# A change to a kernel

A Trainium2 kernel in Tile. Each change is traced through the code before it is run; then its result is given, and at the end why.

## The inputs

From the reference program:

~~~python
D_MODEL = 1024
BATCH = 1
SEQ = 256
DEPTH = 1
HEAD_DIM = 64
GRID_W = 64
NA_HEADS = 8
NA_WIN_ROWS = 8
NA_WIN_COLS = 16
NA_QCOL_BLOCK = 16
NA_KCOL_BLOCK = NA_QCOL_BLOCK + NA_WIN_COLS
DIL_CONFIGS = ((128, 1), (512, 4), (2048, 16))
DIL_HEADS_PER_GROUP = 4
DIL_N_GROUPS = len(DIL_CONFIGS)
DIL_QBLOCK = 64
ROT_DIM = HEAD_DIM // 4
ROPE_THETA = 500000.0
NA_WIDTH = NA_HEADS * HEAD_DIM
DIL_WIDTH = DIL_N_GROUPS * DIL_HEADS_PER_GROUP * HEAD_DIM
DIL_OUT_WIDTH = DIL_HEADS_PER_GROUP * HEAD_DIM
IN_WIDTH = 3 * NA_WIDTH + 3 * DIL_WIDTH + 2 * D_MODEL
PEER_HEADS = 8
PEER_NKEYS = 128
PEER_NEXPERTS = PEER_NKEYS * PEER_NKEYS
PEER_QDIM = 256
PEER_TOPK = 16
PEER_CHUNK = 256
PLE_DIM = 256
RMS_EPS = 1e-6
N_META = 16
EPS = 1e-6
SB_HEADS = 8
SB_HEAD_DIM = D_MODEL // 16
SB_WIDTH = SB_HEADS * SB_HEAD_DIM
SB_BLOCK = 128
GLA_HEADS = 4
GLA_DV = D_MODEL // 8
GLA_DK = GLA_DV // 2
GLA_WIDTH = GLA_HEADS * GLA_DV
GLA_KW = GLA_HEADS * GLA_DK
GLA_GATE_RANK = 16
def setup_inputs(seed=0):
    out = dict(first_inputs(seed))
    for name, value in second_inputs(seed + 1).items():
        if name != "x":
            out[name + "_2"] = value
    return out
def setup_inputs(seed=0):
    import zlib
    import numpy as np
    out = dict(_drawn_inputs(seed))
    spreads = {}
    factors = {'qk_norm_dil': 2.736,
     'norm_ple': 3.172,
     'b_gate_up_2': 2.716,
     'sb_norm_g_2': 9.507,
     'gla_norm_g_2': 16.177,
     'norm2_g_2': 9.083,
     'norm_f_g_2': 8.279}
    for name, (base, spread) in spreads.items():
        noise = np.random.default_rng([zlib.crc32(name.encode()), seed]).standard_normal(out[name].shape)
        drawn = base * np.exp(spread * noise) if base else spread * noise
        out[name] = jnp.asarray(drawn.astype(out[name].dtype))
    for name, factor in factors.items():
        out[name] = (out[name] * factor).astype(out[name].dtype)
    return out
~~~

## The kernel

This version passes the check below. Parts that the changes do not touch are left out, as marked.

~~~python
from contextlib import ExitStack
import numpy as np
import concourse.bass as bass
import concourse.tile as tile
from concourse import mybir
F32 = mybir.dt.float32
F32R = mybir.dt.float32r
F16 = mybir.dt.float16
BF16 = mybir.dt.bfloat16
U32 = mybir.dt.uint32
AF = mybir.ActivationFunctionType
OP = mybir.AluOpType
AX = mybir.AxisListType
NEG = -1.0e30
EPS = 1e-6
TILES = 2
META = 16
LEVELS = 7
GSCALE = 2.0 ** 15
CST = {}
def _columns():
    off, table = 0, {}
    for name, n in (("ident", 128), ("norm_mix", 8), ("norm_ffn", 8), ("norm_ple", 8), ("norm1", 8),
                    ("norm2", 8), ("norm_o", 8), ("b_gate", 2), ("na_q", 1), ("na_k", 1), ("dil_q", 64),
                    ("dil_k", 64), ("cos", 16), ("sin", 16), ("vmask", 8), ("kmask", 32)):
# ... lines 26 to 35 left out
def mixed(lists):
    return [step for steps in zip(*lists) for step in steps]
def _arrays(a):
    f = np.float32
    def col(g):
        return np.ascontiguousarray(np.asarray(g, f).reshape(-1, 128).T)
    def bcast(g):
        return np.ascontiguousarray(np.broadcast_to(np.asarray(g, f).reshape(1, -1), (128, g.size)))
    def moving(w, nk=4, width=256):
        k, n = w.shape
        w = np.asarray(w, f).reshape(k // (128 * nk), nk, 128, n // width, width)
        return np.ascontiguousarray(w.transpose(3, 0, 2, 1, 4)).reshape(-1, 128, 1024)
# ... lines 48 to 94 left out
    def put(dst, name, v):
        s, e = COLS[name]
        dst[:, s:e] = np.asarray(v, f).reshape(128, e - s)
    put(cst, "ident", np.eye(128))
    for name, src in (("norm_mix", "norm_mix"), ("norm_ffn", "norm_ffn"), ("norm_ple", "norm_ple"),
                      ("norm1", "norm1_g_2"), ("norm2", "norm2_g_2")):
        put(cst, name, col(a[src]))
    put(cst, "norm_o", np.concatenate([col(a["sb_norm_g_2"]), col(a["gla_norm_g_2"])], axis=1))
# ... lines 103 to 116 left out
    after = p[:, None] >= p[None, :]
# ... lines 118 to 123 left out
    before = p[:, None] < p[None, :]
# ... lines 125 to 130 left out
        half = 1 << i
        same = p[:, None] // (2 * half) == p[None, :] // (2 * half)
        lev[:, i] = same & (p[:, None] % (2 * half) < half) & (p[None, :] % (2 * half) >= half)
    lev[:, LEVELS] = np.eye(128)
    put(cst2, "gla", lev)
    o["cst2"] = cst2
    return o
def both(parts, k, s=slice(None)):
    t = parts[k // 4]
    return t[:, 0, k % 4, s], t[:, 1, k % 4, s]
class Kernel:
    RAW, AHEAD = 4, 2
    def __init__(self, tc, d, out):
        self.tc, self.nc, self.d, self.out = tc, tc.nc, d, out
        self.tasks, self.done, self.late, self.unsquared = [], set(), False, []
        self.extra = lambda: None
        self.other_table = True
    def c(self, name):
        s, e = COLS[name]
        return self.cst[:, s:e]
    def bank(self):
        return self.ps.tile([128, 512], F32, tag="bank", name="bank")
    def start(self, gen):
        self.tasks.append(gen)
    def tick(self):
        for g in list(self.tasks):
            if next(g, self) is self:
                self.tasks.remove(g)
        self.extra()
        self.second_parts()
    def until(self, *names):
        while not all(n in self.done for n in names):
            self.tick()
    def drain(self):
        while self.tasks:
            self.tick()
    def launch(self, gens, every, *needs):
        while not all(n in self.done for n in needs):
            yield
        for g in gens:
            self.start(g)
            for _ in range(every):
                yield
    def log_exp(self):
        if self.other_table:
            self.nc.scalar.preload_act_table_set("natural_log_exp_and_others")
        self.other_table = False
    def curve(self, out, src, func, **kw):
        self.nc.scalar.activation(out, src, func, **kw)
        self.other_table = True
    def stream(self, units):
        self.units, self.raws, self.parts, self.pending = units, [], {}, []
        self.n_load = self.n_split = self.n_used = 0
    def load_ahead(self):
        while self.n_load < min(self.n_split - len(self.pending) + self.RAW, len(self.units)):
            t = self.stream_pool.tile([128, 1024], F32, tag="raw", name="raw", bufs=self.RAW)
            self.nc.sync.dma_start(t, self.units[self.n_load])
            self.raws.append(t)
            self.n_load += 1
    def split_ahead(self, upto):
        while self.n_split < min(upto, len(self.units)):
            self.second_parts()
            self.load_ahead()
            raw = self.raws[self.n_split]
            parts = [self.stream_pool.tile([128, 1024], F32R, tag=n, name=n, bufs=self.AHEAD + 1)
                     for n in ("hi", "lo")]
            self.nc.scalar.activation(parts[0], raw, AF.Copy)
            self.parts[self.n_split] = parts
            self.pending.append((raw, *parts))
            self.raws[self.n_split] = None
            self.n_split += 1
    def second_parts(self):
        while self.pending:
            raw, hi, lo = self.pending.pop()
            self.nc.vector.tensor_tensor(lo, raw, hi.bitcast(F32), op=OP.subtract)
            self.load_ahead()
    def unit(self, k, ahead=AHEAD):
        i = self.n_used
        self.second_parts()
        self.split_ahead(i + 1 + ahead)
        self.n_used += 1
        return tuple(t.rearrange("p (k n) -> p k n", k=k) for t in self.parts.pop(i))
    def split(self, hi, lo, src):
        self.nc.scalar.activation(hi, src, AF.Copy)
        self.nc.vector.tensor_tensor(lo, src, hi.bitcast(F32), op=OP.subtract)
    def mm3(self, out, l, r, start, stop):
        mm = self.nc.tensor.matmul
        mm(out, l[0], r[0], start=start, stop=False)
        mm(out, l[0], r[1], start=False, stop=False)
        mm(out, l[1], r[0], start=False, stop=stop)
    def refined(self, y, v):
        nc = self.nc
        t = self.small.tile(list(v.shape), F32, tag=f"newton{v.free_size()}", name="newton")
        nc.vector.tensor_tensor(t, y, y, op=OP.mult)
        nc.vector.tensor_tensor(t, t, v, op=OP.mult)
        nc.vector.tensor_scalar(t, t, -0.5, 1.5, op0=OP.mult, op1=OP.add)
        nc.vector.tensor_tensor(y, y, t, op=OP.mult)
    def rsqrt(self, v, y):
        self.nc.scalar.activation(y, v, AF.Ln)
        self.nc.scalar.activation(y, y, AF.Exp, scale=-0.5)
    def squares(self, tt, half):
        junk = self.work.tile([128, 512], BF16, tag="junk", name="junk", bufs=1)
        self.nc.scalar.activation(junk, self.x[:, tt, 512 * half:512 * (half + 1)], AF.Square,
                                  accum_out=self.ss[:, half, tt:tt + 1])
    def scales(self, tts=slice(0, TILES)):
        nc = self.nc
        self.all_squares()
        self.log_exp()
        yield
        v, y = self.v[:, tts], self.y[:, tts]
        nc.vector.tensor_tensor(v, self.ss[:, 0, tts], self.ss[:, 1, tts], op=OP.add)
        nc.vector.tensor_scalar(v, v, 1.0 / 1024, EPS, op0=OP.mult, op1=OP.add)
        self.rsqrt(v, y)
        yield
        self.refined(y, v)
        self.done.add("y")
    def all_squares(self):
        while self.unsquared:
            self.squares(*self.unsquared.pop(0))
    def start_scales(self):
        self.done -= {"y", "spread"}
        self.start(self.scales())
    def spread_scales(self, dst):
        nc = self.nc
        while "y" not in self.done:
            yield
        diag = self.work.tile([128, 4, 128], F32, tag="row4", name="diag", bufs=2)[:, :TILES]
        for tt in range(TILES):
            nc.vector.tensor_scalar(diag[:, tt], self.c("ident"), self.y[:, tt:tt + 1], None, op0=OP.mult)
        yield
        b = self.bank()[:, :256]
        nc.tensor.matmul(b, self.ones, diag.rearrange("p i t -> p (i t)"), start=True, stop=True)
        yield
        nc.scalar.activation(dst, b, AF.Copy)
        self.done.add("spread")
    def pool(self, name, side=None):
        return self.tc.alloc_tile_pool(name=name, bufs=1, side=side, reuse_waits="tile")
    def turn(self, jobs, gain, parts):
        nc = self.nc
        banks = [self.chunks_t(h, half) for h, half, _ in jobs]
        yield
        scaled = []
        for (h, half, cols), b in zip(jobs, banks):
            t = self.work.tile([128, 4, 128], F32, tag="row4", name="turned", bufs=2)[:, :, :b.shape[2]]
            self.gained(t, b, gain, half)
            scaled.append(t)
        for (h, half, cols), t in zip(jobs, scaled):
            nc.scalar.activation(parts[half][:, 0, :, cols], t, AF.Copy)
        yield
        for (h, half, cols), t in zip(jobs, scaled):
            self.second(parts, half, cols, t)
    def chunks_t(self, h, half):
        rows = h.shape[0]
        b = self.bank().rearrange("p (c t) -> p c t", c=4)[:, :, :rows]
        for k in range(4):
            c = 128 * (4 * half + k)
            self.nc.tensor.transpose(b[:, k], h[:, c:c + 128], self.c("ident")[:rows, :rows])
        return b
    def gained(self, dst, b, gain, half):
        self.nc.vector.tensor_tensor(dst, b, gain[:, 4 * half:4 * half + 4, None].to_broadcast(list(b.shape)),
                                     op=OP.mult)
    def second(self, parts, half, cols, src):
        self.nc.vector.tensor_tensor(parts[half][:, 1, :, cols], src, parts[half][:, 0, :, cols].bitcast(F32),
                                     op=OP.subtract)
    def aim(self, gain, parts, off=0):
        self.target = (gain, parts, off)
    def turn_x(self, half):
        gain, parts, off = self.target
        return self.turn([(self.x[:, tt], half, slice(off + 128 * tt, off + 128 * (tt + 1)))
                          for tt in range(TILES)], gain, parts)
    def turn_last(self):
        for _ in self.turn_x(1):
            pass
    def project_n(self, ht, off, banks, extra=None):
        for u in range(2):
            w = self.unit(4)
            for i in range(len(banks)):
                for k in range(4):
                    kk = 4 * u + k
                    if i < TILES:
                        s = slice(off + 128 * i, off + 128 * (i + 1))
                        l = both(ht, kk, s)
                    else:
                        l = both(extra, kk)
                    self.mm3(banks[i], l, (w[0][:, k], w[1][:, k]), kk == 0, kk == 7)
            self.tick()
    def project_t(self, ht, out):
        w = self.unit(8)
        for k in range(8):
            self.mm3(out, (w[0][:, k], w[1][:, k]), both(ht, k), k == 0, k == 7)
        self.tick()
    def begin_t(self, ht, outs):
        w = [self.unit(8, self.AHEAD - 1 - i) for i in range(2)]
        for ks in (range(4), range(4, 8)):
            for (hi, lo), out in zip(w, outs):
                for k in ks:
                    self.mm3(out, (hi[:, k], lo[:, k]), both(ht, k), k == 0, k == 7)
                if self.late:
                    self.turn_last()
                    self.late = False
            self.tick()
        self.split_ahead(self.n_used + self.AHEAD)
    def evacuated(self, dst, src, func=AF.Copy, scale=1.0, name=None):
        self.nc.scalar.activation(dst, src, func, scale=scale)
        self.done.add(name)
        return
        yield
    def add_to_x(self, tt, half, src):
        xs = self.x[:, tt, 512 * half:512 * (half + 1)]
        self.nc.vector.tensor_tensor(xs, xs, src, op=OP.add)
        self.unsquared.append((tt, half))
    def turned(self, half):
        yield
        yield from self.turn_x(half)
        yield
        self.all_squares()
    def out_project(self, m):
        for half in range(2):
            banks = [self.bank() for _ in range(TILES)]
            for j in range(2):
                self.project_n(m, 0, [b[:, 256 * j:256 * (j + 1)] for b in banks])
            for tt in range(TILES):
                self.add_to_x(tt, half, banks[tt])
            if half == 0:
                self.start(self.turned(half))
        self.drain()
        self.late = True
    def first_mixer(self):
        nc, small = self.nc, self.small
        ident = self.c("ident")
        pool = self.pool("mix1")
        gate = pool.tile([128, 16, 256], F32, name="gate")
        oh = pool.tile([128, 6, 256], F32R, name="oh")
        ol = pool.tile([128, 6, 256], F32R, name="ol")
        spread = pool.tile([128, 256], F32, name="spread")
        lasting, pool = pool, self.pool("attend")
        work = pool
        bias = pool.tile([128, 8, 2, 256], F32, name="bias")
        dmask = pool.tile([128, 2, 768], F32, name="dmask")
        na = [pool.tile([128, 4, 256], F32, name=f"na{i}") for i in range(2)]
        dil = [pool.tile([128, 6, 256], F32, name=f"dil{i}") for i in range(2)]
        vna = pool.tile([128, 2, 8, 128], F32, name="vna")
        vdil = pool.tile([128, 2, 12, 128], F32, name="vdil")
        gqk = pool.tile([128, 1], F32, name="gqk")
        nc.gpsimd.memset(vna, 0.0)
        nc.gpsimd.memset(vdil, 0.0)
        ht = self.ht
        self.start_scales()
        self.start(self.spread_scales(spread))
        def load_masks():
            for h in range(8):
                nc.scalar.dma_start(bias[:, h].rearrange("p q k -> p (q k)"), self.d["na_bias"][:, 512 * h:512 * (h + 1)])
                yield
            nc.scalar.dma_start(dmask.rearrange("p q k -> p (q k)"), self.d["dil_mask"])
        self.start(load_masks())
        nc.vector.scalar_tensor_tensor(gqk, self.c("na_q"), 0.125, self.c("na_k"), op0=OP.mult, op1=OP.mult)
        def heads(banks, kind, parts, name):
            xn = work.tile([128, 2, 8, 64], F32, tag="xn", name="xn", bufs=2)
            sq = work.tile([128, 2, 8, 64], F32, tag="sq", name="sq", bufs=1)
            v = small.tile([128, 2, 8], F32, tag="hv", name="hv")
            y = small.tile([128, 2, 8], F32, tag="hy", name="hy")
            while "y" not in self.done:
                yield
            for tt in range(TILES):
                b8 = banks[tt].rearrange("p (h d) -> p h d", d=64)
                y1 = self.y[:, tt:tt + 1]
                nc.scalar.activation(sq[:, tt], b8, AF.Square, scale=y1)
                nc.vector.tensor_scalar(xn[:, tt], b8, y1, None, op0=OP.mult)
            yield
            nc.vector.tensor_reduce(v, sq, AX.X, OP.add)
            nc.vector.tensor_scalar(v, v, 1.0 / 64, EPS, op0=OP.mult, op1=OP.add)
            yield
            self.rsqrt(v, y)
            yield
            self.refined(y, v)
            for tt in range(TILES):
                nc.vector.tensor_tensor(xn[:, tt], xn[:, tt], y[:, tt, :, None].to_broadcast([128, 8, 64]),
                                        op=OP.mult)
            if kind == "dil":
                yield
                for tt in range(TILES):
                    ab = work.tile([128, 2, 8, 16], F32, tag="rot", name="rot", bufs=2)
# ... lines 413 to 440 left out
        def values(banks, dst, n, name):
            for tt in range(TILES):
                v = banks[tt][:, :64 * n].rearrange("p (h d) -> p h d", d=64)
                for r in range(2):
                    nc.scalar.activation(dst[:, tt, r:n:2, 64 * r:64 * (r + 1)], v[:, r:n:2], AF.Copy,
                                         scale=self.y[:, tt:tt + 1])
            self.done.add(name)
            return
            yield
        def scaled(s, den):
            for qt in range(2):
                nc.vector.tensor_scalar(s[:, qt], s[:, qt], den[:, qt:qt + 1], None, op0=OP.mult)
        outs = {}
        def na_head(h):
# ... lines 455 to 461 left out
            s = work.tile([128, 2, 256], F32, tag="s", name="s", bufs=2)
            m = small.tile([128, 2], F32, tag="m", name="m")
            den = small.tile([128, 2], F32, tag="den", name="den")
# ... lines 465 to 481 left out
            pt = work.tile([128, 2, 256], F32, tag="pt", name="pt", bufs=3)
# ... lines 483 to 493 left out
        def dil_head(hh):
# ... lines 495 to 503 left out
            s = work.tile([128, 2, 768], F32, tag="sd", name="sd", bufs=2)
            m = small.tile([128, 2, 2], F32, tag="md", name="md")
            den = small.tile([128, 2], F32, tag="den", name="den")
# ... lines 507 to 520 left out
            for step in range(5):
                yield
                if 1 <= step < 4:
                    pts[step - 1] = work.tile([128, 2, 256], F32, tag="pt", name="pt", bufs=3)
# ... lines 525 to 548 left out
        def gated(nb, b):
            nc.vector.tensor_tensor(gate[:, nb], b, spread, op=OP.mult)
            self.done.add(f"gate{nb}")
            return
            yield
        def attention():
            yield from self.launch([na_head(h) for h in range(8)], 2, "qa", "ka", "va")
            yield from self.launch([dil_head(h) for h in range(4)], 3, "qd", "kd", "qkd", "vd", "vd2")
        self.start(attention())
        for item in plan:
# ... lines 559 to 574 left out
        def weighed_na(u, b):
            g = gate[:, 2 * u:2 * u + 2]
            nc.vector.tensor_tensor(g, g, b, op=OP.mult)
            return
            yield
        def weighed_dil(n0, b):
            gd = gate[:, 8 + n0:10 + n0]
            nc.vector.tensor_tensor(gd, gd, b, op=OP.mult)
            nc.vector.tensor_tensor(gd, gd, gate[:, n0:n0 + 2], op=OP.add)
            half, at = divmod(n0, 4)
            self.split(merged[half][:, 0, at:at + 2], merged[half][:, 1, at:at + 2], gd)
            return
            yield
# ... lines 588 to 599 left out
        merged = [pool.tile([128, 2, 4, 256], F32R, name=f"m{i}") for i in range(2)]
# ... lines 601 to 616 left out
    BY_SCALAR = 2
    FILL_Q, FILL_U, QUIET = 1.4, 1.2, 2
    GROUPS_BY = 122
    def peer(self, gain, keys, sides_apart, aim, prefetch):
        nc, work = self.nc, self.work
        ident = self.c("ident")
        pool = self.pool("peer")
        ga = pool.tile([128, 128, 256], F32, name="ga")
        flat = ga.rearrange("p b t -> p (b t)")
        side = self.pool("picked", "right")
        i1t, i2t = [side.tile([128, 256], F32, name=f"i{i}t") for i in (1, 2)]
        pack = side.tile([128, 256, 2], F16, name="pack")
        top = [flat.shape[1]]
        def scratch(n):
            top[0] -= n
            return flat[:, top[0]:top[0] + n]
        self.log_exp()
        kt = scratch(keys.shape[1])
        nc.scalar.dma_start(kt, keys)
        ht = self.ht
        rows = flat[:, 2048:4096].rearrange("p (i d) -> p i d", i=2)
        turned = flat[:, 4096:6144].rearrange("p (g c t) -> p g c t", g=4, c=4)
        def rescaled():
            while "y" not in self.done:
# ... lines 641 to 646 left out
            for half in range(2):
                banks = [self.chunks_t(rows[:, tt], half) for tt in range(TILES)]
                yield
                for tt in range(TILES):
                    self.gained(turned[:, 2 * half + tt], banks[tt], gain, half)
            self.done.add("rows")
        def replaced():
            jobs = [(half, slice(128 * tt, 128 * (tt + 1)), turned[:, 2 * half + tt])
                    for half in range(2) for tt in range(TILES)]
            for half, cols, t in jobs:
                nc.scalar.activation(ht[half][:, 0, :, cols], t, AF.Copy)
                self.second(ht, half, cols, t)
# ... lines 659 to 663 left out
        def run(budget):
            while fill and budget > 0:
                cost, fn = fill.pop(0)
                fn()
                budget -= cost
# ... lines 669 to 715 left out
        def group(g):
            o2 = side.tile([128, 4, 128], F16, tag="o2", name="o2", bufs=2)
            o1 = work.tile([128, 4, 128], F32, tag="row4", name="o1", bufs=2)
            n = self.BY_SCALAR
            if n:
                away = side.tile([128, n, 128], F16, tag="away", name="away", bufs=1)
# ... lines 722 to 746 left out
        def activated(pair, b):
            s = slice(2 * pair, 2 * pair + 2)
            t0 = 4 * state["groups"]
            if t0 < 256:
                self.curve(ga[:, s, t0:], b[:, :, t0:], AF.Gelu)
            if t0:
                self.curve(b[:, :, :t0], b[:, :, :t0], AF.Gelu)
                nc.vector.tensor_tensor(ga[:, s, :t0], ga[:, s, :t0], b[:, :, :t0], op=OP.mult)
            state["blocks"] = 2 * pair + 2
            return
            yield
# ... lines 758 to 784 left out
        def weigh(i, at=0, n=4):
            a = weights[i] = self.ht[i % 2]
            self.split(a[:, 0, at:at + n], a[:, 1, at:at + n], ga[:, 4 * i + at:4 * i + at + n])
        def add_rows(blk, v, tt, halves):
            i, j = divmod(blk, 4)
            s = slice(128 * tt, 128 * (tt + 1))
            for ai, vi in ((0, 0), (0, 1), (1, 0)):
                for n in halves:
                    nc.tensor.matmul(acc[tt][n], weights[i][:, ai, j, s], v[vi][:, n],
                                     start=blk == 0 and ai == 0 and vi == 0, stop=blk == 127 and ai == 1)
        for at in range(4):
# ... lines 796 to 815 left out
        for at, (tt, n) in enumerate(order):
# ... lines 817 to 829 left out
    def top_k(self, score, scratch, i1t, i2t, pack):
# ... lines 831 to 844 left out
        def best(dst, idx, src):
            return [
                (0.2, lambda: nc.vector.max(dst[:, 0:8], src)),
                (0.2, lambda: nc.vector.max_index(idx[:, 0:8], dst[:, 0:8], src)),
                (0.2, lambda: nc.vector.match_replace(src, dst[:, 0:8], src, low)),
                (0.2, lambda: nc.vector.max(dst[:, 8:16], src)),
                (0.2, lambda: nc.vector.max_index(idx[:, 8:16], dst[:, 8:16], src)),
            ]
        def listed(tt, j):
            return best(v[:, tt, j], ix[:, tt, j], score[:, tt, j])
        def sums(tt, part):
            v2 = v[:, tt].rearrange("p (h s) k -> p h s k", s=2)
            a, nb, c = ((slice(0, 3), 16, slice(0, 48)), (slice(3, 16), 4, slice(48, 100)))[part]
            na = a.stop - a.start
            nc.vector.tensor_tensor(cand[:, tt, :, c].rearrange("p h (a b) -> p h a b", a=na),
                                    v2[:, :, 0, a, None].to_broadcast([128, 8, na, nb]),
                                    v2[:, :, 1, None, 0:nb].to_broadcast([128, 8, na, nb]), op=OP.add)
        def places(tt, side):
            src = ix[:, tt].rearrange("p (h s) k -> p h s k", s=2)[:, :, side, :, None]
            nc.scalar.activation(spread[:, tt, side], src.to_broadcast([128, 8, 16, 16]), AF.Copy)
        def unpacked():
            nc.vector.tensor_copy(t, pos)
            nc.vector.tensor_scalar(flag, t, 47.5, None, op0=OP.is_gt)
            for i, (op, n) in enumerate(((OP.logical_shift_right, 4), (OP.bitwise_and, 15),
                                         (OP.logical_shift_right, 2), (OP.bitwise_and, 3))):
                nc.vector.tensor_scalar(ints[i], pos, n, None, op0=op)
        def places_of(side):
            less = (9.0, 0.0)[side]
            nc.vector.scalar_tensor_tensor(t, ints[2 + side], less, ints[side], op0=OP.subtract, op1=OP.subtract)
            nc.vector.tensor_tensor(t, t, flag, op=OP.mult)
            nc.vector.tensor_tensor(ab[side], t, ints[side], op=OP.add)
        def found(tt, side):
            w = ab[side].rearrange("p (t h k) -> p t h k", t=2, h=8)[:, tt, :, None, :].to_broadcast([128, 8, 16, 16])
            io = self.iota16[:, None].to_broadcast([128, 8, 16, 16])
            nc.vector.tensor_tensor(eq[side], w, io, op=OP.is_equal)
        def taken(tt, side):
            nc.vector.tensor_tensor(eq[side], eq[side], spread[:, tt, side], op=OP.mult)
        def added(tt, side):
            e = eq[side]
            for n in (8, 4, 2):
                nc.vector.tensor_tensor(e[:, :, 0:n], e[:, :, 0:n], e[:, :, n:2 * n], op=OP.add)
            nc.vector.tensor_tensor(chosen[side].rearrange("p (t h k) -> p t h k", t=2, h=8)[:, tt],
                                    e[:, :, 0], e[:, :, 1], op=OP.add)
        def exps():
            g = chosen[2].rearrange("p (t h k) -> p t h k", t=2, h=8)
            nc.vector.tensor_tensor(g, sc, sc[:, :, :, 0:1].to_broadcast([128, 2, 8, 16]), op=OP.subtract)
            self.log_exp()
            for tt in range(TILES):
                nc.scalar.activation(g[:, tt], g[:, tt], AF.Exp, scale=self.y[:, tt:tt + 1])
        def gates():
            g = chosen[2].rearrange("p (j k) -> p j k", k=16)
            den = self.small.tile([128, 16], F32, tag="gden", name="gden")
            nc.vector.tensor_reduce(den, g, AX.X, OP.add)
            nc.vector.reciprocal(den, den)
            nc.vector.tensor_tensor(g, g, den[:, :, None].to_broadcast([128, 16, 16]), op=OP.mult)
        def turning():
            yield
            banks = []
            for tt in range(TILES):
                b = self.bank().rearrange("p (j t) -> p j t", j=4)
                for j in range(3):
                    nc.tensor.transpose(b[:, j], chosen[j][:, 128 * tt:128 * (tt + 1)], self.c("ident"))
                banks.append(b)
            yield
            for tt, b in enumerate(banks):
                ts = slice(128 * tt, 128 * (tt + 1))
                nc.scalar.activation(i1t[:, ts], b[:, 0], AF.Copy)
                nc.scalar.activation(i2t[:, ts], b[:, 1], AF.Copy)
                nc.scalar.activation(pack[:, ts, 1], b[:, 2], AF.Copy, scale=GSCALE)
                nc.vector.scalar_tensor_tensor(pack[:, ts, 0], b[:, 2], GSCALE, pack[:, ts, 1],
                                               op0=OP.mult, op1=OP.subtract)
            self.done.add("chosen")
        def selected():
            every = [(tt, side) for side in range(2) for tt in range(TILES)]
            ops = [(0.6, lambda tt=tt, part=part: sums(tt, part)) for part, tt in every]
            for h in range(0, 8, 2):
                ops.extend(mixed([best(sc[:, tt, h + k], pos.rearrange("p (t h k) -> p t h k", t=2, h=8)[:, tt, h + k],
                                       cand[:, tt, h + k]) for tt in range(TILES) for k in range(2)]))
                ops.append((0.0, lambda i=h // 2: places(*every[i])))
            ops += [(0.3, exps), (1.4, unpacked), (0.8, lambda: places_of(0)), (0.8, lambda: places_of(1)), (0.8, gates)]
            for tt, side in every:
                ops += [(1.2, lambda tt=tt, side=side, step=step: step(tt, side)) for step in (found, taken, added)]
            ops.append((0.1, lambda: self.start(turning())))
            return ops
        return listed, selected
    def ready_side(self):
        self.side = self.pool("side", "right")
        self.p_parts = [self.side.tile([128, 2, 256], F32R, name=n) for n in ("ph", "pl")]
        pt = self.work.tile([128, 4, 128], F32, tag="row4", name="ptr", bufs=2)
        self.nc.scalar.dma_start(pt.rearrange("p k t -> p (k t)"), self.d["pT"])
        yield
        pt = pt.rearrange("p (k a) t -> p k (a t)", k=2)
        self.split(*self.p_parts, pt)
    def side_input(self):
        nc = self.nc
        ht = self.ht
        self.lasting = self.pool("mixer")
        pool = self.pool("gated")
        ph, pl = self.p_parts
        pw = pool.tile([128, 2, 1024], F32, name="pw")
        self.start_scales()
        self.start(self.ready_mixer(pool))
        for u in range(2):
            w = self.unit(2)
            for tt in range(TILES):
                b = self.bank()
                s = slice(128 * tt, 128 * (tt + 1))
                for k in range(2):
                    self.mm3(b, (ph[:, k, s], pl[:, k, s]), (w[0][:, k], w[1][:, k]), k == 0, k == 1)
                if u == 0 and tt == 1 and self.late:
                    self.start(self.turn_x(1))
                    self.late = False
                self.tick()
                self.start(self.evacuated(pw[:, tt, 512 * u:512 * (u + 1)], b))
        self.until("y")
        self.aim(self.c("norm1"), self.mixer_x, META)
        def gated(half, banks):
            s = slice(512 * half, 512 * (half + 1))
            for tt in range(TILES):
                g = pool.tile([128, 512], F32, tag="sg", name="sg", bufs=2)
                self.curve(g, banks[tt], AF.Sigmoid, scale=self.y[:, tt:tt + 1])
                nc.vector.tensor_tensor(banks[tt], g, pw[:, tt, s], op=OP.mult)
                self.add_to_x(tt, half, banks[tt])
        for half in range(2):
            banks = [self.bank() for _ in range(TILES)]
            for j in range(2):
                self.project_n(ht, 0, [b[:, 256 * j:256 * (j + 1)] for b in banks])
            gated(half, banks)
            if half == 0:
                self.start(self.turned(half))
        self.drain()
        self.late = True
        pool.release()
        self.side.release()
    def ready_mixer(self, passing):
        nc, pool = self.nc, self.lasting
        self.mixer_x = [pool.tile([128, 2, 4, 272], F32R, name=f"mx{i}") for i in range(2)]
        c2 = pool.tile([128, N_CST2], F32, name="c2")
        rc = {}
        for name in ("tri", "metatri", "sel", "ones", "neg"):
            s, e = COLS[name]
            rc[name] = pool.tile([128, e - s], F32R, name="r_" + name)
        rc["ident"] = pool.tile([128, 128], F32R, name="rident")
        w_up = pool.tile([META, 256], F32, name="w_up")
        mss = pool.tile([META, 2], F32, name="mss")
        meta = passing.tile([META, 1024], F32, name="meta")
        mrow = passing.tile([META, 1024], F32, name="mrow")
        nc.scalar.dma_start(meta, self.d["meta"])
        nc.scalar.dma_start(c2, self.d["cst2"])
        nc.scalar.dma_start(w_up, self.d["w_up"])
        def k2(name):
            s, e = COLS[name]
            return c2[:, s:e]
        self.mixer = (rc, k2, w_up)
        yield
        yield
        nc.scalar.activation(mrow, meta, AF.Square, accum_out=mss[:, 0:1])
        nc.vector.tensor_scalar(mss[:, 0:1], mss[:, 0:1], 1.0 / 1024, EPS, op0=OP.mult, op1=OP.add)
        self.rsqrt(mss[:, 0:1], mss[:, 1:2])
        yield
        self.refined(mss[:, 1:2], mss[:, 0:1])
        nc.vector.tensor_scalar(mrow, meta, mss[:, 1:2], None, op0=OP.mult)
        yield
        for half in range(2):
            yield from self.turn([(mrow, half, slice(0, META))], self.c("norm1"), self.mixer_x)
            yield
        for name in ("tri", "metatri", "sel", "ones", "neg"):
            nc.vector.tensor_copy(rc[name], k2(name))
        nc.vector.tensor_copy(rc["ident"], self.c("ident"))
    def second_mixer(self):
        nc = self.nc
        pool = work = self.main = self.pool("mix2")
        rc, k2, w_up = self.mixer
        ht = self.mixer_x
        repeated = [t[:, :, :, 0:128] for t in self.ht]
        glr = pool.tile([META, 272], F32, name="glr")
        gq = pool.tile([128, 2, 272], F32, name="gq")
        gk = pool.tile([128, 2, 272], F32, name="gk")
        sq = pool.tile([128, 4, 256], F32, name="sq_t")
        sk = pool.tile([128, 4, 272], F32, name="sk_t")
        cum = pool.tile([128, 2, 272], F32, name="cum")
        sv = pool.tile([128, 2, 512], F32, name="sv")
        gv = pool.tile([128, 2, 512], F32, name="gv")
        gr = pool.tile([128, 2, 512], F32, name="gr")
        svm = pool.tile([128, 8, 64], F32, name="svm")
        gvm = pool.tile([META, 512], F32, name="gvm")
        cat = pool.tile([128, 2, 1024], F32, name="cat")
        spread = pool.tile([128, 272], F32, name="spread")
        nc.gpsimd.memset(spread[:, :META], 1.0)
        self.start_scales()
        self.start(self.spread_scales(spread[:, META:]))
        def repeat_meta():
            for half in range(2):
                for part in range(2):
                    src = ht[half][:, part, :, None, 0:META].bitcast(F32)
                    nc.vector.tensor_copy(repeated[half][:, part].rearrange("p k (h j) -> p k h j", h=8),
                                          src.to_broadcast([128, 4, 8, META]))
                yield
        self.start(repeat_meta())
        def decay():
            while "glr" not in self.done:
                yield
            y = pool.tile([128, 2, 272], F32, name="decay_y", tag="sq", bufs=2)
            e = pool.tile([128, 2, 272], F32, name="decay_e", tag="sq", bufs=2)
            bs = [self.bank()[:, :272] for _ in range(2)]
            for j in range(2):
                nc.tensor.matmul(bs[j], w_up[:, 128 * j:128 * (j + 1)], glr, start=True, stop=True)
            yield
            for j in range(2):
                nc.vector.tensor_scalar(y[:, j], bs[j], self.c("b_gate")[:, j:j + 1], None, op0=OP.add)
            nc.vector.scalar_tensor_tensor(e, y, -1.0, y, op0=OP.mult, op1=OP.max)
            yield
            nc.scalar.activation(e, e, AF.Exp, scale=-1.0)
            nc.scalar.activation(e, e, AF.Ln, bias=1.0)
            yield
            nc.vector.scalar_tensor_tensor(y, y, 0.0, e, op0=OP.min, op1=OP.subtract)
            for j in range(2):
                for s, n in ((0, META), (META, 128), (META + 128, 128)):
                    nc.vector.tensor_tensor_scan(cum[:, j, s:s + n], self.ones[:, :n], y[:, j, s:s + n], 0.0,
                                                 op0=OP.mult, op1=OP.add)
            self.done.add("cum")
        def scaled(dst, name, b, scale=1.0, off=0, rows=128):
            while "spread" not in self.done:
                yield
            nc.vector.scalar_tensor_tensor(dst, b[:rows, off:], scale, spread[:rows, off:], op0=OP.mult, op1=OP.mult)
            self.done.add(name)
        def features(*args):
            b = self.bank()[:, :272]
            self.project_t(ht, b)
            self.start(scaled(*args[:2], b, *args[2:]))
        self.start(decay())
        first = [self.bank()[:, :272] for _ in range(2)]
        self.begin_t(ht, first)
        self.start(scaled(glr, "glr", first[0], rows=META))
        self.start(scaled(gq[:, 0], "gq0", first[1], 0.125))
        features(gq[:, 1], "gq1", 0.125)
        for j in range(2):
            features(gk[:, j], f"gk{j}")
        self.start(self.linear(pool, k2, gq, gk, gv, gvm, gr, cum, cat))
        self.start(self.stick(pool, k2, rc, rc["ident"], sq, sk, sv, svm, cat))
        for j in range(4):
            features(sq[:, j], f"sq{j}", 0.125, META)
            features(sk[:, j], f"sk{j}")
        def rows(what, dst, banks):
            for tt in range(TILES):
                act = self.curve if what == "gr" else nc.scalar.activation
                act(dst[:, tt], banks[tt], AF.Silu if what == "gr" else AF.Copy, scale=self.y[:, tt:tt + 1])
            if what == "sv":
                nc.vector.tensor_tensor(svm, banks[2].rearrange("p (h d) -> p h d", h=8),
                                        self.c("vmask")[:, :, None].to_broadcast([128, 8, 64]), op=OP.mult)
            elif what == "gv":
                nc.scalar.activation(gvm, banks[2][:META], AF.Copy)
            else:
                self.log_exp()
            self.done.add(what)
            return
            yield
        for what, dst in (("sv", sv), ("gv", gv), ("gr", gr)):
            banks = [self.bank() for _ in range(2 if what == "gr" else 3)]
            for j in range(2):
                self.project_n(ht, META, [b[:, 256 * j:256 * (j + 1)] for b in banks], repeated)
            self.start(rows(what, dst, banks))
        self.drain()
        parts = [t[:, :, :, 0:256] for t in ht]
        for half in range(2):
            for _ in self.turn([(cat[:, tt], half, slice(128 * tt, 128 * (tt + 1))) for tt in range(TILES)],
                               self.c("norm_o"), parts):
                pass
        self.aim(self.c("norm2"), self.ht)
        self.out_project(parts)
        pool.release()
        self.lasting.release()
    def head_norm(self, src, dst, heads):
        nc = self.nc
        n = 512 // heads
        sq = self.main.tile([128, heads, n], F32, tag="sq", name="sq", bufs=2)
        v = self.small.tile([128, heads], F32, tag=f"nv{heads}", name="nv")
        y = self.small.tile([128, heads], F32, tag=f"ny{heads}", name="ny")
        s = src.rearrange("p (h d) -> p h d", h=heads)
        nc.scalar.activation(sq, s, AF.Square)
        yield
        nc.vector.tensor_reduce(v, sq, AX.X, OP.add)
        nc.vector.tensor_scalar(v, v, 1.0 / n, EPS, op0=OP.mult, op1=OP.add)
        yield
        self.rsqrt(v, y)
        yield
        self.refined(y, v)
        nc.vector.tensor_tensor(dst.rearrange("p (h d) -> p h d", h=heads), s,
                                y[:, :, None].to_broadcast([128, heads, n]), op=OP.mult)
    def stick(self, pool, k2, rc, rident, sq, sk, sv, svm, cat):
        nc, work = self.nc, pool
        mm = nc.tensor.matmul
        sv4 = sv.rearrange("p t (h d) -> p t h d", h=8)
        ats = [pool.tile([128, 3, 128], F32, name=f"at{h}") for h in range(8)]
        am = pool.tile([128, 256], F32, name="am")
        kbd = pool.tile([128, 4, 8, META], F32, name="kbd")
        def softplus(z, n, mask, out):
            e = work.tile([128, n], F32, tag=f"e{n}", name="e3", bufs=2 if mask is not None else 1)
            sp = work.tile([128, n], F32, tag=f"sp{n}", name="sp", bufs=2 if mask is not None else 1)
            hi = work.tile([128, n], F32R, tag=f"sph{n}", name="sph", bufs=2 if mask is not None else 1)
            lo = work.tile([128, n], F32R, tag=f"spl{n}", name="spl", bufs=2 if mask is not None else 1)
# ... lines 1146 to 1155 left out
        def meta_keys():
# ... lines 1157 to 1162 left out
            def products(dst, start, stop):
                for a in range(4):
                    mm(dst, kbd[:, a].rearrange("p h j -> p (h j)"), sq[:, a], start=start and a == 0,
                       stop=stop and a == 3, skip_group_check=True)
            products(z, True, True)
            yield
            parts = []
            yield from softplus(z, 256, None, parts)
            yield
            while state["heads"] < 8:
# ... lines 1173 to 1179 left out
        def head(h):
# ... lines 1181 to 1188 left out
            parts = []
            yield from softplus(z, 384, k2("below"), parts)
            yield
            for part in parts:
# ... lines 1193 to 1237 left out
    def linear(self, pool, k2, gq, gk, gv, gvm, gr, cum, cat):
        nc, work = self.nc, pool
        mm = nc.tensor.matmul
        s16 = 1.0 / 16.0
# ... lines 1242 to 1246 left out
        attn = [pool.tile([128, 4, 128], F32, name=f"attn{i}") for i in range(2)]
        for t in attn:
            nc.gpsimd.memset(t, 0.0)
        last = pool.tile([128, 2, 1], F32, name="last")
        qb = pool.tile([128, 2, 256], F32, name="qb")
        qm = pool.tile([128, 2, 256], F32, name="qm")
        k7 = pool.tile([128, 2, 128], F32, name="k7")
        km = pool.tile([128, 2, META], F32, name="km")
        s01 = pool.tile([128, 4, 128], F32, name="s01")
        sm = pool.tile([META, 4, 256], F32, name="sm")
        state = {"levels": 0}
        def level(i):
            if i < LEVELS:
                half = 1 << i
                x = work.tile([128, 2, 256], F32, tag="x", name="x", bufs=3)
                e = work.tile([128, 2, 256], F32, tag="xe", name="xe", bufs=2)
                def cut(t):
                    return t.rearrange("p a (n w) -> p a n w", w=2 * half)
# ... lines 1265 to 1288 left out
        while not all(n in self.done for n in ("cum", "gq0", "gq1", "gk0", "gk1")):
# ... lines 1290 to 1343 left out
    def ready_finish(self):
        self.side = self.pool("side", "right")
        self.norm_f = self.side.tile([128, 1024], F32, name="norm_f")
        self.nc.scalar.dma_start(self.norm_f, self.d["normf"].to_broadcast([128, 1024]))
        return
        yield
    def finish_tile(self, tt):
        nc = self.nc
        ends = [self.work.tile([128, 512], F32, tag="row4", name="end", bufs=2) for _ in range(2)]
        steps = self.scales(slice(tt, tt + 1))
        next(steps)
        for half in range(2):
# ... lines 1356 to 1362 left out
        for half in range(2):
            s = slice(512 * half, 512 * (half + 1))
            nc.sync.dma_start(self.out[128 * tt:128 * (tt + 1), s], ends[half])
    STAGES = ("mix1", "peer1", "ple", "mix2", "peer2")
    def stage_units(self, name):
        d = self.d
        names = {"mix1": ("w_qkv", "w_gates", "w_bna", "w_bdil", "w_out"), "peer1": ("w_q1", "u1", "v1"),
                 "ple": ("w_ple", "w_pg"), "mix2": ("w2_t", "w2_n", "w_out2"), "peer2": ("w_q2", "u2", "v2")}[name]
        return [d[n][i] for n in names for i in range(d[n].shape[0])]
    def build(self, stages=STAGES):
        nc, tc, d = self.nc, self.tc, self.d
        with ExitStack() as ctx:
            ctx.enter_context(tc.manual_schedule())
            const = ctx.enter_context(tc.tile_pool(name="const", bufs=1))
            self.stream_pool = ctx.enter_context(tc.tile_pool(name="stream", bufs=2))
            self.small = ctx.enter_context(tc.tile_pool(name="small", bufs=2))
            self.work = ctx.enter_context(tc.tile_pool(name="work", bufs=1))
            self.ps = ctx.enter_context(tc.tile_pool(name="ps", bufs=8, space=bass.MemoryType.PSUM))
            self.x = const.tile([128, TILES, 1024], F32, name="x")
# ... lines 1382 to 1385 left out
            self.cst = const.tile([128, N_CST], F32, name="cst")
            nc.scalar.dma_start(self.cst, d["cst"])
            self.ht = [const.tile([128, 2, 4, 256], F32R, name=f"ht{i}") for i in range(2)]
            self.ones = const.tile([128, 128], F32, name="all_ones")
            self.iota = const.tile([128, 128], F16, name="iota")
            self.ss = const.tile([128, 2, TILES], F32, name="ss")
            self.v = const.tile([128, TILES], F32, name="ms")
            self.y = const.tile([128, TILES], F32, name="y")
            self.iota16 = const.tile([128, 16, 16], F16, name="iota16")
# ... lines 1395 to 1405 left out
            if stages[0] == "mix2":
                self.lasting = self.pool("mixer")
                passing = self.pool("passing")
                self.start(self.ready_mixer(passing))
                self.drain()
                passing.release()
                self.aim(self.c("norm1"), self.mixer_x, META)
            else:
                self.aim(self.c(gains[stages[0]]), self.ht)
# ... lines 1415 to 1437 left out
def kernel(**inputs):
    import concourse.bacc as bacc
    from concourse.bass_utils import run_bass_kernel_spmd
    arrays = _arrays({k: np.asarray(v) for k, v in inputs.items()})
    nc = bacc.Bacc("TRN2", target_bir_lowering=False, num_devices=1)
    feed, d = {}, {}
    for name, a in arrays.items():
        feed[f"in_{name}_dram"] = a
        d[name] = nc.dram_tensor(f"in_{name}_dram", a.shape, mybir.dt.from_np(a.dtype), kind="ExternalInput").ap()
    out = nc.dram_tensor("out_0_dram", (256, 1024), F32, kind="ExternalOutput").ap()
# ... lines 1448 to 1452 left out
~~~

## The check

Each version is built for the chip and then run in the instruction-level simulator with its race detector on. The run must end, and the outputs must be finite and agree with the reference within bounds. A version can fail by a data race, a semaphore race, a deadlock, NaN or inf, wrong values, a read of memory that it has not written, or a refusal by the build. The simulator fills memory that was never written with NaN and refuses most reads of bytes that still belong to an earlier tile. Tile gives a tile its slot at its first write; tiles of one tag take their slots in the order in which the code first writes them, while other ready work may be reordered; a deadlock over slots is found when the kernel is built.

## Change 1, to the kernel above

~~~diff
--- before.py
+++ after.py
@@ -999,11 +999,13 @@
         yield
         yield
         nc.scalar.activation(mrow, meta, AF.Square, accum_out=mss[:, 0:1])
+        yield
         nc.vector.tensor_scalar(mss[:, 0:1], mss[:, 0:1], 1.0 / 1024, EPS, op0=OP.mult, op1=OP.add)
         self.rsqrt(mss[:, 0:1], mss[:, 1:2])
         yield
         self.refined(mss[:, 1:2], mss[:, 0:1])
         nc.vector.tensor_scalar(mrow, meta, mss[:, 1:2], None, op0=OP.mult)
+        yield
         yield
         for half in range(2):
             yield from self.turn([(mrow, half, slice(0, META))], self.c("norm1"), self.mixer_x)
~~~

### Trace

1. The diff, in order.
 - Hunk line A adds a `yield` in `ready_mixer` between the `Square` activation into `mss[:, 0:1]` and the `tensor_scalar` on it.
 - Hunk line B adds a `yield` after the `mrow` multiply, next to an existing one.
 - No tile, shape or index changes. What moves is the tick at which later parts of `ready_mixer` are emitted, including its two `self.turn` calls, which use tag `bank` (8 slots) and tag `row4` (`bufs=2`).

2. Line A: is `mss` or `mrow` harmed by the gap? `mrow` takes the squares, then is overwritten by `tensor_scalar(mrow, meta, ...)`. Nothing outside `ready_mixer` names the tiles `mss`, `mrow` or `meta`. `accum_out=mss[:, 0:1]` writes before the `tensor_scalar` reads, and Tile makes the semaphores for both. This closes.

3. Does the generator still end before `pool.release()` frees `meta` and `mrow`? `self.drain()` stands before `pool.release()` and loops `while self.tasks`. It closes there, and `rc` is also filled before `second_mixer`.

4. Tick numbers in `side_input`. The first loop ticks once per (u, tt): ticks 1 to 4. `scales` ends at tick 3, so `self.until("y")` adds none. Each `project_n` ticks twice, and each half calls it twice: half 0 gives ticks 5 to 8, half 1 gives 9 to 12. `turned(0)` is started after tick 8, behind `ready_mixer` in `self.tasks`.

5. `ready_mixer` before the change: DMAs at 1, empty at 2, `Square` through `rsqrt` at 3, `mrow` at 4, first `turn` transposes at 5, `gained` at 6, `second` at 7. The second `turn` transposes at 8, runs `gained` at 9 and `second` at 10; the copies come at 11.
 After: `Square` at 3, `rsqrt` at 4, `mrow` at 5, empty at 6, transposes at 7, `gained` at 8, `second` at 9. Second `turn`: transposes at 10, `gained` at 11, `second` at 12, copies at 13 in the drain.

6. `turned(0)` in both versions: tick 9 stops at its first `yield`; tick 10 emits the two `chunks_t` calls; tick 11 emits two `gained` calls; tick 12 emits two `second` calls. Before, `ready_mixer` had finished with its `row4` tile at tick 10. Now both generators reach `gained` at tick 11.

7. Are two slots of `row4` enough at tick 11? Each `turned` tile is first written by `gained` and last read by `second`, one tick later.
 - `ready_mixer` runs first: `gained` writes t1 (slot 0), and ACT copies it.
 - `turned(0)` follows: `gained` writes t2 (slot 1), then `gained` writes t3. t3 is the third live tile, so it needs the slot of t1.
 - t1 is released by `self.second(parts, half, cols, t)`, a `tensor_tensor` on the Vector engine emitted at tick 12.
 In emitted order on the Vector queue: gained t1, gained t2, gained t3, then second t1. The third waits for the fourth, which stands behind it on the same engine. The Trainium skill's PSUM page states that the VectorE queue is strict FIFO, so if the emitted order is kept, nothing passes the blocked instruction.

8. Could a scheduler move second t1 ahead? It is ready once ACT has filled the high part, and first-write order of the tag would still hold. But `build` enters `tc.manual_schedule()`, which points to the emitted order being kept; its exact effect is not printed. This is the one way out.

9. One earlier `row4` user: `turn_x(1)` in the first loop, if `late`, writes its two tiles at tick 3 and reads them last at tick 4. `ready_mixer` now takes its first `row4` tile at tick 8 and lets it go at tick 9. Those do not overlap; only tick 11 does.

10. PSUM banks: at tick 10 the live ones are the two of half 1, one from `ready_mixer` and two from `turned`, within 8 slots. The two half 0 banks are read by `gated` emitted before tick 9. This closes.

11. Do the two generators write the same bytes of `mixer_x`? `ready_mixer` writes columns 0:16 and `turned(0)` writes from `META` on, so the columns are disjoint. Values are unaffected by the delay.

12. Weighing: the ordering of `mss`, the lifetime of the passing pool, the banks and the columns all hold. The fault is three live `row4` tiles over two slots at tick 11, with the releasing instruction behind the waiting one on the Vector queue. The forecast is a slot deadlock found when the kernel is built, unless the builder moves `second` forward.

Verdict before the run: it deadlocks (chance of passing: 12 in 100).

### Result

The version deadlocked.

~~~text
DeadlockException: Deadlock detected!
Tile turned_11963 (needed by I-11964, InstTensorTensor from kernel.py::290) is waiting for a slot of tag 'row4' of pool 'work' (bufs=2); all of that tag's slots are held by turned_11958, turned_11961.
Tile raw_11968 (needed by I-11969, InstDMACopy from kernel.py::187) is waiting for a slot of tag 'raw' (without tag= or offset=, a tile's tag is its name) of pool 'stream' (bufs=4); all of that tag's slots are held by raw_11810, raw_11843, raw_11884, raw_11929.
If the tiles on a line above must be live at the same time, raise bufs= for their tag or give some of them another tag.
  line 1450, in kernel: with tile.TileContext(nc) as tc:
~~~

## Trying a fix

Step 7 found it: turned_11958 is t1, turned_11961 t2, and I-11964 first writes t3, turned_11963; the raw_11968 line follows. The repair can emit t1's `second` before tick 11's later `gained` calls; dropping the old `yield` between the two meta turns does so, keeping both new ones.

~~~diff
--- before.py
+++ after.py
@@ -1010,5 +1010,4 @@
         for half in range(2):
             yield from self.turn([(mrow, half, slice(0, META))], self.c("norm1"), self.mixer_x)
-            yield
         for name in ("tri", "metatri", "sel", "ones", "neg"):
             nc.vector.tensor_copy(rc[name], k2(name))
~~~

The second meta turn now transposes at tick 9, runs `gained` at 10 and `second` at 11. `ready_mixer` precedes `turned(0)` in `self.tasks`, so that `second` releases t1 before t3 needs its slot. No space is added, and the one meta bank at tick 9 joins two of half 1. The `rc` copies move to tick 11, where their data are ready. A left-out use of `row4` is the small remaining risk. Chance of passing: 93 in 100.

The patched version passed the check.

The patched version passed, so the retimed meta turn removes the build's refusal; it was not run on a chip. The patch cures the fault with no added wait or space and keeps both new `yield`s. It gives up the old tick between the meta turns and the one before the `rc` copies. `second` now shares tick 11 with `turned(0)`'s writes, so order in `self.tasks` protects it. That margin was not tested alone.

## Why change 1 failed

The deciding rule comes from the message: a tile waits until a slot of its tag is free. Because the read that would free t1's slot comes after the waiting write on the same engine, and `tc.manual_schedule()` keeps each engine's instructions in the emitted order, neither can go first. Before the change, `ready_mixer` read its last `row4` tile at tick 10, one tick ahead of `turned(0)`'s first write at tick 11; it was that emission order, not the size of the gap, that protected these lines.

On a chip. The build stops while the instructions are being ordered, so no program exists and nothing reaches a chip.

The trace in hindsight. The forecast was right, by the right cause. Step 7 decided it, on the tick counts of steps 5 and 6, which recount and hold. Step 8 left open whether the builder could bring `second` forward under `tc.manual_schedule()`, whose effect is not printed; the message settles that it did not here. The bank count of step 10 recounts to five of eight, and the columns of step 11 are disjoint. With only one of the added `yield`s, `second` of t1 would also be emitted in tick 11 ahead of the two writes, so both seem needed for the fault; that was not run. The patched version has the same order at tick 11 with both kept, and it passed.

To carry over. When a change adds or moves a `yield` in one of several generators that draw tiles of one tag, number the ticks of each and count, in emission order, the tiles first written before the last use of the earliest one, against `bufs`. A count above `bufs` deadlocks only if every last use that could free a slot stands behind the waiting write, on its engine or through a dependency; otherwise the write only waits.
